# A change to a kernel

A Trainium2 kernel in raw Bass. Each change is traced through the code before it is run; then its result is given, and at the end why.

## The inputs

From the reference program:

~~~python
D_MODEL = 1024
BATCH = 1
SEQ = 1024
DEPTH = 1
SSM_WIDTH = D_MODEL // 2
SSM_GROUP = 16
SSM_GROUPS = SSM_WIDTH // SSM_GROUP
SSM_STATE = 64
SSM_CHUNK_MAX = 512
DT_MIN = 1e-3
DT_MAX = 1e-1
ATTN_HEADS = 8
HEAD_DIM = 64
ATTN_WIDTH = ATTN_HEADS * HEAD_DIM
IDX_HEADS = 8
IDX_DIM = 64
IDX_SCALE = (IDX_HEADS * IDX_DIM) ** -0.5
TOPK_MAX = 256
Q_BLOCK = 128
RMS_EPS = 1e-6
IN_WIDTHS = (
    SSM_WIDTH,
    SSM_WIDTH,
    ATTN_WIDTH,
    HEAD_DIM,
    HEAD_DIM,
    ATTN_WIDTH,
    IDX_HEADS * IDX_DIM,
    IDX_DIM,
    IDX_HEADS,
    D_MODEL,
    D_MODEL,
)
IN_COLS = sum(IN_WIDTHS)
IN_SPLITS = tuple(int(s) for s in np.cumsum(IN_WIDTHS)[:-1])
D_MIX = 2 * D_MODEL
D_ATT = D_MIX // 2
ATT_HEAD_DIM = 64
ATT_HEADS = D_ATT // ATT_HEAD_DIM
ATT_STEPS = 128
DILATIONS = (1, 4, 16)
D_SSM = D_MIX - D_ATT
SSM_HEAD_DIM = 64
SSM_HEADS = D_SSM // SSM_HEAD_DIM
SSM_GROUPS_2 = 2
SSM_STATE_2 = 128
CONV_WIDTH = 4
CHUNK = 128
NORM_EPS = 1e-5
def setup_inputs(seed=0):
    out = dict(first_inputs(seed))
    for name, value in second_inputs(seed + 1).items():
        if name != "x":
            out[name + "_2"] = value
    return out
def setup_inputs(seed=0):
    import zlib
    import numpy as np
    out = dict(_drawn_inputs(seed))
    spreads = {}
    factors = {'norm_g': 8.0,
     'b_mod': 8.0,
     'a_re': 64.0,
     'a_im': 64.0,
     'b_re': 64.0,
     'b_im': 64.0,
     'c_re': 64.0,
     'c_im': 64.0,
     'log_dt': 64.0,
     'b_glu': 50.274,
     'conv_b_2': 3.46,
     'ln_b_2': 2.676}
    for name, (base, spread) in spreads.items():
        noise = np.random.default_rng([zlib.crc32(name.encode()), seed]).standard_normal(out[name].shape)
        drawn = base * np.exp(spread * noise) if base else spread * noise
        out[name] = __import__('jax').numpy.asarray(drawn.astype(out[name].dtype))
    for name, factor in factors.items():
        out[name] = (out[name] * factor).astype(out[name].dtype)
    return out
~~~

## The kernel

This version passes the check below. Parts that the changes do not touch are left out, as marked.

~~~python
from contextlib import ExitStack
import numpy as np
import concourse.bass as bass
from concourse import mybir
F32 = mybir.dt.float32
BF16 = mybir.dt.bfloat16
ALU = mybir.AluOpType
ACT = mybir.ActivationFunctionType
AX_X = mybir.AxisListType.X
P = 128
SEQ = 1024
D = 1024
KD = D // P
NT = SEQ // P
# ... lines 15 to 23 left out
DH = 64
# ... lines 25 to 28 left out
NORM_EPS = 1e-5
HEADS2 = 16
CHUNK = 128
# ... lines 32 to 57 left out
def weight_plan():
    loads = ["mod0", "mod1", "mod2", "mod3", "small", "qi", "xa", "za", "glu", "ga0", "ga1", "ao", "q", "zb",
             "gb0", "gb1", "bo", "gate0", "gate1", "out0", "out1", "dt", "xbc0", "xbc1", "xbc2", "zs0", "zs1"]
    loads += [f"pair{j}" for j in range(8)] + [f"wo{j}" for j in range(4)]
    return loads
LOADS = weight_plan()
def unit_plan():
    count = {"small": 6, "glu": 16, "ao": 16, "bo": 16, "dt": 1, "gate0": 1, "gate1": 1}
    for n in range(4):
        count[f"mod{n}"] = 1
        count[f"wo{n}"] = 4
    units, first = [], {}
# ... lines 70 to 75 stand in the diff
SPLIT_LOADS = [n for n in LOADS if n not in WHOLE]
LOW, HIGH = 0, 1
PRODUCTS = ((LOW, HIGH), (HIGH, LOW), (HIGH, HIGH))
WIDE_BANKS = 4
# ... lines 80 to 86 stand in the diff
            return v
    return None
def layer_kernel(nc, x, loads, params, consts, rows, alibi, out, x2_dram):
    ctx = ExitStack()
    with ctx:
        def sb(name, shape):
            return ctx.enter_context(nc.sbuf_tensor(name, shape, F32))
        def sem(name):
            return ctx.enter_context(nc.semaphore(name))
        W = sb("W", [P, 2, LOADW])
        hT = sb("hT", [P, KD, SEQ])
# ... lines 98 to 101 left out
        ps = ctx.enter_context(nc.psum_tensor("ps", [P, 8, BANK], F32))
        def area(a, n, pattern=None, **k):
            v = arena[:, a:a + n]
            return v.rearrange(pattern, **k) if pattern else v
        def par(name):
            return pk[:, PARAMS[name]]
# ... lines 108 to 121 left out
        def little(n, pattern=None, **k):
            v = small[:, cursor[0]:cursor[0] + n]
            cursor[0] += n
            return v.rearrange(pattern, **k) if pattern else v
        ident, tri, ones = con("ident"), con("tri"), con("ones")
# ... lines 127 to 136 left out
        vw = area(10752, 1024, "p (t c) -> p t c", t=NT)
# ... lines 138 to 157 left out
        Z = area(0, 8192, "p (t d) -> p t d", t=NT)
        xs = area(8192, 8192, "p (t d) -> p t d", t=NT)
        mixS = area(8192, 8192, "p (f t) -> p f t", f=KD)
        BTf = area(16384, 2048, "p (g t) -> p g t", g=2)
        CTf = area(18432, 2048, "p (g t) -> p g t", g=2)
        Btok = area(20480, 2048, "p (t g n) -> p t g n", t=NT, g=2)
# ... lines 164 to 176 stand in the diff
        pq = [area(16384 + 4096 * s, 1024) for s in range(2)]
# ... lines 178 to 183 stand in the diff
        nlog = area(30720, 1024)
        res = area(0, 8192, "p (t d) -> p t d", t=NT)
        lng = area(24576, 1024)
        lnb = area(25600, 1024)
        at1 = dict(sbuf=[area(28160 + 1024 * s, 1024) for s in range(2)],
                   pt=[area(30208 + 512 * s, 512) for s in range(2)])
        at2 = dict(sbuf=[area(26624 + 1024 * s, 1024) for s in range(2)],
                   pt=[area(28672 + 512 * s, 512) for s in range(2)])
# ... lines 192 to 197 stand in the diff
        shf = little(8)
        gam = little(8)
        half_pi = little(1)
        dts, ard, aid, kk, th, r1, r2 = (little(16) for _ in range(7))
        pw = little(160, "p (r k g) -> p r k g", r=2, k=5)
        coef = little(32, "p (r g) -> p r g", r=2)
        frac = little(16)
        rho = little(16)
        mx = little(8)
        mneg4 = little(4)
        den = little(128)
        rden = little(16)
        modv = little(16)
        dtr, dtv, adt, cst, ecs, dte, ctot = (little(128) for _ in range(7))
        aexp = little(16)
        nmu = little(8)
# ... lines 214 to 216 left out
        s_unit = sem("unit_multiplied")
        s_free = sem("unit_evacuated")
# ... lines 219 to 222 left out
        s_zero = sem("key_halves_zeroed")
        s_h2 = sem("second_hT_high")
        s_mixh = {n: sem(f"{n}_mix_high") for n in ("ssm", "att")}
# ... lines 226 to 251 left out
        s_row = sem("rows_loaded")
# ... lines 253 to 258 left out
        s_dtv = sem("dt_vector")
        s_dta = sem("dt_scalar")
        s_conv = sem("channels_convolved")
        s_silu = sem("channels_activated")
        s_ct = sem("channels_transposed")
        s_xs = sem("channels_placed")
        s_cum = sem("decay_sums_made")
        s_cume = sem("decay_sums_copied")
        s_csb = sem("decay_rows_made")
        s_dif = sem("decay_rows_read")
        s_xg = sem("scaled_inputs_ready")
        s_dec = sem("decays_ready")
        s_mt = sem("masked_products_ready")
# ... lines 272 to 277 stand in the diff
        s_zs = sem("pair_gate_ready")
        s_ln = [sem(f"layernorm_{w}") for w in ("sum", "mean", "squares", "var", "root", "row")]
        s_out = sem("output_stored")
        s_att = [{w: sem(f"att{b}_{w}") for w in ("scores", "biased", "exp", "transposed", "copied", "weighted",
# ... lines 282 to 289 stand in the diff
        items2 = [(h, i, i, h) for h in range(HEADS2) for i in range(NT)]
        def groups_of(items):
            n, out_ = 0, []
            for it in items:
                blocks, mine = it[2] + 1, []
                for b in range(0, blocks, 4):
                    mine.append((n, b, min(4, blocks - b)))
                    n += 1
# ... lines 298 to 304 stand in the diff
                if n >= 2:
                    sp.wait_ge(s_unit, unit_end(LOADS[n - 2]))
                nc.sync.dma_start(W[:, n % 2, :], loads[n]).then_inc(s_w[n % 2], 16)
            nc.sync.dma_start(pk[:], params).then_inc(s_par, 16)
            load(0)
# ... lines 310 to 312 left out
            for n in range(1, len(LOADS)):
                load(n)
        @block.gpsimd
        def _(pool):
            chain = [0]
            def link(ins):
                chain[0] += 1
                ins.then_inc(s_g, 1)
                pool.wait_ge(s_g, chain[0])
            def mult(o, a, b):
                return nc.gpsimd.tensor_tensor(o, a, b, ALU.mult)
            def split(name):
                n = LOADS.index(name)
                pool.wait_ge(s_w[n % 2], 16 * (n // 2 + 1))
                w = W[:, n % 2, :]
                nc.gpsimd.tensor_tensor(low(w), w, high(w), ALU.subtract).then_inc(s_pack, 1)
                pool.wait_ge(s_pack, SPLIT_LOADS.index(name) + 1)
            nc.gpsimd.memset(kT1[64:128, :], 0.0).then_inc(s_zero, 1)
            nc.gpsimd.memset(kiT[64:128, :], 0.0).then_inc(s_zero, 1)
            nc.gpsimd.memset(kT1_odd[0:64, :], 0.0).then_inc(s_zero, 1)
            nc.gpsimd.memset(kiT_odd[0:64, :], 0.0).then_inc(s_zero, 1)
# ... lines 334 to 337 left out
            for b in range(4):
# ... lines 339 to 371 left out
                nc.gpsimd.tensor_tensor(sinT, cosT, sinT, ALU.subtract).then_inc(s_turn, 1)
                pool.wait_ge(s_turn, b + 1)
            for c in range(8):
# ... lines 375 to 377 left out
                pool.wait_ge(s_free, FIRST["glu"] + 2 * c + 2)
# ... lines 379 to 381 left out
            for i in range(16):
                pool.wait_ge(s_free, FIRST["ao"] + i + 1)
# ... lines 384 to 386 left out
            for i in range(16):
                pool.wait_ge(s_free, FIRST["bo"] + i + 1)
# ... lines 389 to 391 left out
                nc.gpsimd.tensor_tensor(m, m, tmp[i % 4], ALU.add).then_inc(s_comb, 1)
# ... lines 393 to 398 left out
            nc.gpsimd.dma_start(bgate, rows[0]).then_inc(s_row, 16)
            nc.gpsimd.dma_start(frow, rows[1]).then_inc(s_row, 16)
            pool.wait_ge(s_gate, 1)
            pool.wait_ge(s_xr, 16)
            for i in range(16):
                pool.wait_ge(s_free, FIRST["out0"] + i + 1)
                cols = slice((i // 8) * 512, (i // 8) * 512 + 512)
                link(mult(tmp[i % 4], tmp[i % 4], gate[:, cols]))
                nc.gpsimd.tensor_tensor(XR[:, i % 8, cols], XR[:, i % 8, cols], tmp[i % 4], ALU.add).then_inc(s_comb, 1)
                pool.wait_ge(s_comb, 41 + i)
            nc.gpsimd.dma_start(dist, alibi[0]).then_inc(s_alibi, 16)
            nc.gpsimd.dma_start(nlog, alibi[1]).then_inc(s_alibi, 16)
            split("dt")
            split("xbc0")
            for t in range(NT):
                pool.wait_ge(s_x2, t + 1)
                nc.gpsimd.dma_start(x2_dram[t], XR[:, t, :]).then_inc(s_x2st, 16)
            for name in ("xbc1", "xbc2", "zs0", "zs1", "pair0", "pair1"):
                split(name)
# ... lines 418 to 426 stand in the diff
            for j in range(8):
                pool.wait_ge(s_free, FIRST[f"pair{j}"] + 8)
                z_ = YA[:, :, j * P:(j + 1) * P]
                t_ = zt.rearrange("p (t c) -> p t c", t=NT)
                link(mult(t_, t_, z_))
                nc.gpsimd.tensor_tensor(z_, z_, t_, ALU.add).then_inc(s_zs, 1)
                pool.wait_ge(s_zs, j + 1)
                split(f"pair{j + 2}" if j < 6 else f"wo{j - 6}")
            pool.wait_ge(s_nrm["att"][4], 16)
            pool.wait_ge(s_x2st, 16 * NT)
            nc.gpsimd.dma_start(res[:], x2_dram.rearrange("t p d -> p t d")).then_inc(s_xr, 16)
            nc.gpsimd.dma_start(lng, rows[2]).then_inc(s_row, 16)
            nc.gpsimd.dma_start(lnb, rows[3]).then_inc(s_row, 16)
            split("wo2")
            split("wo3")
            for t in range(NT):
                pool.wait_ge(s_ln[5], t + 1)
                nc.gpsimd.dma_start(out[t * P:(t + 1) * P, :], res[:, t, :]).then_inc(s_out, 16)
            pool.wait_ge(s_out, 16 * NT)
        @block.tensor
        def _(pe):
            mm = nc.tensor.matmul
            def operands(name, i):
# ... lines 450 to 480 left out
                if name in ("out0", "out1", "zs0", "zs1"):
                    src = mT if name[0] == "o" else hT
                    return KD, [(full, lambda k: acts(src, k, i * P, P), lambda k: weights(KD, k, 0, 512))]
                if name == "dt":
                    return KD, [(slice(t * 16, t * 16 + 16), lambda k, t=t: acts(hT, k, t * P, P),
                                 lambda k: weights(KD, k, 0, 16)) for t in range(NT)]
                if name[:4] == "pair" and i >= 4:
                    return KD, [(slice(j * 256, j * 256 + 256), lambda k, t=2 * (i - 4) + j: acts(hT, k, t * P, P),
                                 lambda k: weights(KD, k, 256, 256)) for j in range(2)]
                if name[:2] == "wo":
                    return 16, [(slice(j * 256, j * 256 + 256),
# ... lines 492 to 512 stand in the diff
                            if len(right.shape) == 3:
                                o = o.rearrange("p (a b) -> p a b", a=right.shape[1])
                            last = mm(o, left, right, start=(k == 0), stop=(k == steps - 1))
                            continue
# ... lines 517 to 523 stand in the diff
            def turn_tiles(src, made, read, count0=0):
                for n in range(16):
                    k, half = n // 2, n % 2
                    if n >= 4:
                        pe.wait_ge(read, n - 3)
                    for j in range(4):
# ... lines 530 to 536 stand in the diff
                    outer, inner, i, _ = items[n]
                    pe.wait_ge(sems["copied"], g + 1)
                    if b0 == 0 and inner == 0 and outer >= 2:
                        pe.wait_ge(sems["read"], outer - 1)
                    pt = tiles["pt"][g % 2]
                    for j in range(nb):
                        last = mm(ps[:, 6 + outer % 2, inner * DH:(inner + 1) * DH], pt[:, j * P:(j + 1) * P],
                                  v_of(items[n], b0 + j), start=(b0 + j == 0), stop=(b0 + j == i))
                    last.then_inc(sems["weighted"], 1)
                for n in range(len(items) + 1):
                    if n < len(items):
                        i = items[n][2]
                        if n >= 1:
                            pe.wait_ge(sems["biased"], n)
                        q, k = q_of(items[n]), k_of(items[n])
                        keys = P * (i + 1)
                        for a in range(0, keys, BANK):
# ... lines 554 to 559 stand in the diff
                            if g >= 2:
                                pe.wait_ge(sems["copied"], g - 1)
                            for j in range(nb):
                                last = nc.tensor.transpose(ps[:, 4 + g % 2, j * P:(j + 1) * P],
                                                           tiles["sbuf"][(n - 1) % 2][:, (b0 + j) * P:(b0 + j + 1) * P],
                                                           ident)
                            last.then_inc(sems["transposed"], 1)
                            if pending is not None:
                                weigh(pending)
                            pending = (n - 1, g, b0, nb)
                    if extra is not None:
                        extra(n)
                weigh(pending)
# ... lines 573 to 581 left out
            pe.wait_ge(s_free, unit_end("qi"))
# ... lines 583 to 596 left out
            pe.wait_ge(s_free, unit_end("xa"))
# ... lines 598 to 637 left out
            pe.wait_ge(s_free, unit_end("zb"))
            pe.wait_ge(s_ysm, 4)
            def y_turn(n):
# ... lines 641 to 647 left out
                                                   ytile[:, (i % 2) * 512 + j * P:(i % 2) * 512 + (j + 1) * P], ident)
                    last.then_inc(s_att[0]["yT"], 1)
# ... lines 650 to 656 stand in the diff
            units("gb1")
            units("bo")
            units("gate0")
            units("gate1")
            pe.wait_ge(s_comb, 40)
            units("out0")
            units("out1")
# ... lines 664 to 667 left out
            def turn_channels(ct):
                pe.wait_ge(s_silu, ct + 1)
                src = cxs[ct % 2] if ct < 8 else BTf[:, ct - 8, :]
# ... lines 671 to 676 left out
            for ct in range(CONV_TILES):
                for half in range(2):
# ... lines 679 to 724 stand in the diff
                      lambda it: (pk_odd if it[3] % 2 else pkT)[(it[3] // 2) % 2],
                      lambda it, b: pv_[(it[3] // 2) % 2][:, b, DH * (it[3] % 2):DH * (it[3] % 2) + DH],
                      at2, next_pair)
            pe.wait_ge(s_nrm["att"][3], NT)
            turn_tiles(YA, s_nrm["att"][4], s_nrm["att"][5])
            pe.wait_ge(s_nrm["att"][5], 16)
            for j in range(4):
                units(f"wo{j}")
        @block.scalar
        def _(act):
            A = nc.scalar.activation
            chain = [0]
            def link(ins):
                chain[0] += 1
                ins.then_inc(s_a, 1)
                act.wait_ge(s_a, chain[0])
            def evac(u):
                name, i = UNITS[u]
                act.wait_ge(s_unit, u + 1)
# ... lines 744 to 748 left out
                elif name == "small" and i < 4:
                    even, odd = (kT1, kT1_odd) if i < 2 else (kiT, kiT_odd)
                    if i == 0:
                        act.wait_ge(s_zero, 4)
# ... lines 753 to 796 left out
                elif name[:4] == "pair":
# ... lines 798 to 802 left out
                    if i == 0 and j == 0:
                        act.wait_ge(s_zero, 8)
# ... lines 805 to 815 left out
                last.then_inc(s_free, 1)
            def evacs(name):
                for u in range(FIRST[name], unit_end(name)):
                    evac(u)
            def squares(src, sem_, junk):
                for t in range(NT):
                    last = A(junk(t), src[:, t, :], ACT.Square, accum_out=ss[:, t:t + 1])
                    if t < NT - 1 and junk(t) is junk(t + 1):
                        link(last)
                last.then_inc(sem_, 1)
# ... lines 826 to 830 left out
            def attention(sems, items, groups, tiles, extra=None):
                for n in range(len(items) + 1):
                    if n < len(items):
                        keys = P * (items[n][2] + 1)
                        act.wait_ge(sems["biased"], n + 1)
                        t = tiles["sbuf"][n % 2][:, 0:keys]
                        outer, inner = items[n][0], items[n][1]
                        if outer >= 2 and inner == 0:
                            act.wait_ge(sems["read"], outer - 1)
                        A(t, t, ACT.Exp, bias=mneg4[:, n % 4:n % 4 + 1], scale=-1.0,
                          accum_out=den[:, (outer % 2) * 8 + inner:(outer % 2) * 8 + inner + 1]).then_inc(sems["exp"], 1)
                    if extra is not None:
                        extra(n)
            act.wait_ge(s_par, 32)
            A(csil, par("c"), ACT.Silu).then_inc(s_csil, 1)
# ... lines 846 to 848 left out
            A(rs, rs, ACT.Sqrt).then_inc(s_root, 1)
            A(dts, par("ldt"), ACT.Exp).then_inc(s_prm, 1)
# ... lines 851 to 856 left out
            A(rho, ard, ACT.Exp, scale=4.0).then_inc(s_prm, 1)
            A(th, th, ACT.Sin)
            A(r2, r2, ACT.Sin, scale=-1.0, bias=half_pi).then_inc(s_prm, 1)
# ... lines 860 to 868 left out
            for b in range(4):
# ... lines 870 to 878 left out
                A(TP.rearrange("p g m -> p (g m)"), ps[:, 6, :], ACT.Copy).then_inc(s_ste, 1)
# ... lines 880 to 909 left out
            A(rs, rs, ACT.Sqrt).then_inc(s_root, 1)
# ... lines 911 to 915 left out
            act.wait_ge(s_dtv, 1)
            link(A(dtv, dtv, ACT.Exp, scale=-1.0))
            A(aexp, par("alog"), ACT.Exp)
            A(dtv, dtv, ACT.Ln, bias=1.0).then_inc(s_dta, 1)
            def activate(ct):
# ... lines 921 to 923 left out
                dst = cxs[ct % 2] if ct < 8 else (BTf[:, ct - 8, :] if ct < 10 else CTf[:, ct - 10, :])
                A(dst, acc[ct % 2], ACT.Silu, bias=par("convb")[:, ct:ct + 1]).then_inc(s_silu, 1)
            for ct in range(CONV_TILES):
                for half in range(2):
                    evac(FIRST["xbc0"] + 2 * ct + half)
                if ct >= 1:
# ... lines 930 to 975 stand in the diff
            V = nc.vector
            def link(ins):
                chain[0] += 1
                ins.then_inc(s_v, 1)
                dve.wait_ge(s_v, chain[0])
            def mult(o, a, b):
                return V.tensor_tensor(o, a, b, ALU.mult)
            def norm_scale(squares_in, mean_out, root_in, eps):
                dve.wait_ge(squares_in[0], squares_in[1])
                V.tensor_scalar(rs, ss, 1.0 / D, eps, ALU.mult, ALU.add).then_inc(mean_out, 1)
                dve.wait_ge(root_in[0], root_in[1])
                link(V.reciprocal(rs, rs))
            def attention(sems, items, groups, tiles, bias_of, close):
                def copies(n):
                    for g, b0, nb in groups[n]:
                        dve.wait_ge(sems["transposed"], g + 1)
                        if g >= 2:
                            dve.wait_ge(sems["weighted"], g - 1)
                        V.tensor_copy(tiles["pt"][g % 2][:, 0:nb * P], ps[:, 4 + g % 2, 0:nb * P])\
                            .then_inc(sems["copied"], 1)
                for n in range(len(items) + 2):
                    if n < len(items):
                        dve.wait_ge(sems["scores"], n + 1)
                        if n >= 2:
                            dve.wait_ge(sems["transposed"], groups[n - 2][-1][0] + 1)
                        keys = P * (items[n][2] + 1)
                        V.tensor_tensor_reduce(tiles["sbuf"][n % 2][:, 0:keys],
                                               ps[:, 2:4, :].rearrange("p a b -> p (a b)")[:, 0:keys], bias_of(items[n]),
                                               1.0, BIG, ALU.add, ALU.min,
                                               mneg4[:, n % 4:n % 4 + 1]).then_inc(sems["biased"], 1)
                    if 1 <= n <= len(items):
                        copies(n - 1)
                    if n >= 2 and items[n - 2][1] == 7:
                        outer = items[n - 2][0]
                        dve.wait_ge(sems["weighted"], groups[n - 2][-1][0] + 1)
                        r8 = rden[:, (outer % 2) * 8:(outer % 2) * 8 + 8]
                        link(V.reciprocal(r8, den[:, (outer % 2) * 8:(outer % 2) * 8 + 8]))
                        close(outer, ps[:, 6 + outer % 2, :].rearrange("p (a d) -> p a d", a=8),
                              r8.unsqueeze(2).to_broadcast([P, 8, DH]))
# ... lines 1015 to 1017 left out
            for t in range(NT):
                V.tensor_scalar(XR0[:, t, :], XR0[:, t, :], rs[:, t:t + 1], None, ALU.mult).then_inc(s_xn, 1)
            dve.wait_ge(s_free, 4)
# ... lines 1021 to 1023 left out
            for n in range(16):
                k = n // 2
                dve.wait_ge(s_xt, n + 1)
                V.tensor_scalar(hT[:, k, (n % 2) * 512:(n % 2) * 512 + 512], ps[:, 4 + n % 4, :], sc1[:, k:k + 1],
                                shf[:, k:k + 1], ALU.mult, ALU.add).then_inc(s_ht, 1)
# ... lines 1029 to 1087 left out
            for i in range(2, NT):
                for h in range(HEADS1):
# ... lines 1090 to 1094 left out
                    else:
                        dve.wait_ge(s_ixa, n)
                        V.scalar_tensor_tensor(sc_at(i), relu_sl[n % 2][:, 0:keys], w, sc_at(i), ALU.mult,
                                               ALU.add).then_inc(s_ixa, 1)
# ... lines 1099 to 1105 left out
            for b in range(4):
# ... lines 1107 to 1148 left out
                V.tensor_tensor(gr, by_pair(rot_a), by_pair(rot_b), ALU.subtract).then_inc(s_hout, 1)
# ... lines 1150 to 1176 left out
            dve.wait_ge(s_free, unit_end("gate1"))
            dve.wait_ge(s_row, 32)
            V.tensor_tensor(gate, gate, bgate, ALU.add).then_inc(s_gate, 1)
# ... lines 1180 to 1185 left out
            for n in range(16):
                dve.wait_ge(s_h2, n + 1)
                v = hT[:, n // 2, (n % 2) * 512:(n % 2) * 512 + 512]
                V.tensor_tensor(low(v), ps[:, 4 + n % 4, :], high(v), ALU.subtract).then_inc(s_ht2, 1)
            for s in range(2):
                link(V.memset(raw[s][:, 0:3], 0.0))
            dve.wait_ge(s_free, unit_end("dt"))
# ... lines 1193 to 1195 left out
            V.tensor_tensor(dtv, dtv, dtr, ALU.max).then_inc(s_dtv, 1)
# ... lines 1197 to 1199 left out
            V.tensor_scalar(adt, adt, -1.0, None, ALU.mult).then_inc(s_dtv, 2)
# ... lines 1201 to 1205 left out
            for ct in range(CONV_TILES):
                dve.wait_ge(s_free, FIRST["xbc0"] + 2 * ct + 2)
                if ct >= 2:
                    dve.wait_ge(s_silu, ct - 1)
                a = acc[ct % 2]
                link(V.tensor_scalar(a, raw[ct % 2][:, 0:1024], par("convw")[:, 4 * ct:4 * ct + 1], None, ALU.mult))
                for w in range(1, 4):
                    ins = V.scalar_tensor_tensor(a, raw[ct % 2][:, w:w + 1024],
                                                 par("convw")[:, 4 * ct + w:4 * ct + w + 1], a, ALU.mult, ALU.add)
# ... lines 1215 to 1218 left out
                if ct >= 2:
                    place(ct - 2)
            dve.wait_ge(s_conv, CONV_TILES)
# ... lines 1222 to 1260 stand in the diff
                    V.tensor_scalar(src[:, t, :], src[:, t, :], rs[:, t:t + 1], None, ALU.mult).then_inc(sems[3], 1)
                for n in range(16):
                    dve.wait_ge(high_done, n + 1)
                    v = dst[:, n // 2, (n % 2) * 512:(n % 2) * 512 + 512]
                    V.scalar_tensor_tensor(low(v), ps[:, 4 + n % 4, :], gains[:, n // 2:n // 2 + 1], high(v),
                                           ALU.mult, ALU.subtract).then_inc(sems[5], 1)
            norm_rows(Z, mixS, par("ssmg"), s_nrm["ssm"], s_mixh["ssm"])
            dve.wait_ge(s_alibi, 32)
            def bias2(it):
                h, i = it[3], it[2]
                t = TB[h % 2]
                if it[1] == 0:
                    link(V.scalar_tensor_tensor(t, dist, SLOPES[h], nlog, ALU.mult, ALU.add))
                return t[:, 896 - P * i:1024]
            def close2(h, o, r):
                j = h // 2
                dve.wait_ge(s_zs, j + 1)
                y = YA[:, :, h * DH:(h + 1) * DH]
                link(mult(y, o, y))
                mult(y, y, r).then_inc(s_att[1]["read"], 1)
# ... lines 1281 to 1286 stand in the diff
                dve.wait_ge(s_unit, u + 1)
# ... lines 1288 to 1304 stand in the diff
    def tiles(w, cols=None):
        k = w.shape[0] // P
        o = np.zeros((P, k, LOADW // k), np.float32)
# ... lines 1308 to 1315 left out
    q2, k2, v2, z2, zs2, xbc2, dt2 = np.split(w_in2, np.cumsum([1024, 1024, 1024, 1024, 1024, 1536]), axis=1)
# ... lines 1317 to 1388 left out
~~~

## The check

Each version is built for the chip and then run in the instruction-level simulator with its race detector on. The run must end, and the outputs must be finite and agree with the reference within bounds. A version can fail by a data race, a semaphore race, a deadlock, NaN or inf, wrong values, a read of memory that it has not written, or a refusal by the build. The simulator fills memory that was never written with NaN and refuses most reads of bytes that still belong to an earlier tile.

## Change 1, to the kernel above

~~~diff
--- before.py
+++ after.py
@@ -70,6 +70,9 @@
     for name in LOADS:
         first[name] = len(units)
         units += [(name, i) for i in range(count.get(name, 8))]
+    a = first["zs0"]
+    units[a:a + 16] = [(f"zs{m % 2}", m // 2) for m in range(16)]
+    first["zs1"] = a + 1
     return units, first
 UNITS, FIRST = unit_plan()
 WHOLE = set(LOADS[:LOADS.index("dt")])
@@ -80,7 +83,7 @@
 PAIR0 = FIRST["pair0"]
 PAIR_END = FIRST["wo0"]
 def unit_bank(u):
-    return u % 2 if PAIR0 <= u < PAIR_END else u % WIDE_BANKS
+    return u % 2 if FIRST["zs0"] <= u < PAIR_END else u % WIDE_BANKS
 def bank_before(u):
     for v in range(u - 1, -1, -1):
         if unit_bank(v) == unit_bank(u):
@@ -164,13 +167,11 @@
         raw = [area(22528 + 1028 * s, 1028) for s in range(2)]
         acc = [area(24584 + 1024 * s, 1024) for s in range(2)]
         cxs = [area(26632 + 1024 * s, 1024) for s in range(2)]
-        dif = area(22528, 1024, "p (h l) -> p h l", h=8)
-        dif_flat = dif.rearrange("p h l -> p (h l)")
-        dec = area(23552, 1024, "p (h l) -> p h l", h=8)
-        xg = area(24576, 1024)
-        xgd = area(25600, 1024)
+        decay = [area(22528 + 1024 * s, 1024, "p (h l) -> p h l", h=8) for s in range(2)]
+        xg = [area(24576 + 512 * s, 512) for s in range(2)]
+        xgd = [area(25600 + 512 * s, 512) for s in range(2)]
         hst = area(26624, 1024)
-        cbm = area(27648, 128)
+        cbm = [area(27648, 128), area(29312, 128)]
         yt = area(27776, 1024)
         yt2 = area(28800, 512)
         YA = area(0, 8192, "p (t d) -> p t d", t=NT)
@@ -178,6 +179,7 @@
         pkT = [area(17408 + 4096 * s, 1024) for s in range(2)]
         pv_ = [area(18432 + 4096 * s, 1024, "p (t c) -> p t c", t=NT) for s in range(2)]
         pk_odd = [area(19456 + 4096 * s, 1024) for s in range(2)]
+        pkt8 = area(8192, 8192, "p (t d) -> p t d", t=NT)
         mixA = area(16384, 8192, "p (f t) -> p f t", f=KD)
         TB = [area(24576 + 1024 * s, 1024) for s in range(2)]
         dist = area(29696, 1024)
@@ -192,6 +194,7 @@
         zt = little(1024)
         kT1_odd = zt
         ss = little(8)
+        ss2 = little(8)
         rs = little(8)
         csil = little(8)
         sc1 = little(8)
@@ -272,6 +275,7 @@
         s_yd = sem("chunk_outputs_made")
         s_yo = sem("chunk_outputs_read")
         s_st = sem("state_zeroed")
+        s_gated = sem("chunks_gated")
         s_nrm = {n: [sem(f"{n}_{w}") for w in ("squares", "mean", "root", "scaled", "transposed", "placed")]
                  for n in ("ssm", "att")}
         s_alibi = sem("alibi_loaded")
@@ -282,8 +286,7 @@
                                                   "read", "yT", "yT_used")} for b in (1, 2)]
         block = ctx.enter_context(nc.Block())
         def unit_end(name):
-            n = LOADS.index(name)
-            return FIRST[LOADS[n + 1]] if n + 1 < len(LOADS) else len(UNITS)
+            return max(u for u, (load, _) in enumerate(UNITS) if load == name) + 1
         def sc_at(i):
             return SC[:, 64 * i * (i + 1):64 * i * (i + 1) + P * (i + 1)]
         items1 = [(i, h, i, h) for i in range(NT) for h in range(HEADS1)]
@@ -298,7 +301,6 @@
                 out_.append(mine)
             return out_
         groups1, groups2 = groups_of(items1), groups_of(items2)
-        PAIR_UNIT_STEPS = range(0, 16, 2)
         @block.sync
         def _(sp):
             def load(n):
@@ -418,9 +420,10 @@
             for m in range(16):
                 pool.wait_ge(s_dec, m + 1)
                 pool.wait_ge(s_dif, m + 1)
-                mult(dec, dec, cbm.unsqueeze(1).to_broadcast([P, 8, CHUNK])).then_inc(s_mt, 1)
+                d = decay[m % 2]
+                mult(d, d, cbm[m % 2].unsqueeze(1).to_broadcast([P, 8, CHUNK])).then_inc(s_mt, 1)
                 pool.wait_ge(s_mt, m + 1)
-            pool.wait_ge(s_nrm["ssm"][5], 16)
+            pool.wait_ge(s_yd, 16)
             for s in range(2):
                 nc.gpsimd.memset(pkT[s][64:128, :], 0.0).then_inc(s_zero, 1)
                 nc.gpsimd.memset(pk_odd[s][0:64, :], 0.0).then_inc(s_zero, 1)
@@ -492,21 +495,26 @@
                                  lambda k, t=2 * i + j: acts(mixA if k < 8 else mixS, k % 8, t * P, P),
                                  lambda k: weights(16, k, 0, 256)) for j in range(2)]
                 return KD, [(full, lambda k: weights(KD, k, (i // 2) * P, P), lambda k: acts(hT, k, half, 512))]
-            def unit(u):
+            def unit(u, share=None):
                 name, i = UNITS[u]
                 n = LOADS.index(name)
                 whole = name in WHOLE
-                if i == 0:
+                if i == 0 and share != 1:
                     if whole:
                         pe.wait_ge(s_w[n % 2], 16 * (n // 2 + 1))
                     else:
                         pe.wait_ge(s_pack, SPLIT_LOADS.index(name) + 1)
                 before = bank_before(u)
-                if before is not None:
+                if before is not None and share != 1:
                     pe.wait_ge(s_free, before + 1)
                 steps, pieces = operands(name, i)
+                some = range(steps)
+                if share is not None and len(pieces) == 1:
+                    some = some[:steps // 2] if share == 0 else some[steps // 2:]
+                elif share is not None:
+                    pieces = pieces[:len(pieces) // 2] if share == 0 else pieces[len(pieces) // 2:]
                 for cols, lhs, rhs in pieces:
-                    for k in range(steps):
+                    for k in some:
                         left, right = lhs(k), rhs(k)
                         o = ps[:, unit_bank(u), cols]
                         if whole:
@@ -517,7 +525,8 @@
                         for a, b in PRODUCTS:
                             last = mm(o, left[:, :, a], right[:, :, b], start=(k == 0 and (a, b) == PRODUCTS[0]),
                                       stop=(k == steps - 1 and (a, b) == PRODUCTS[-1]))
-                last.then_inc(s_unit, 1)
+                if share != 0:
+                    last.then_inc(s_unit, 1)
             def units(name):
                 for u in range(FIRST[name], unit_end(name)):
                     unit(u)
@@ -530,7 +539,7 @@
                         last = nc.tensor.transpose(ps[:, 4 + n % 4, j * P:(j + 1) * P],
                                                    src[:, 4 * half + j, k * P:(k + 1) * P], ident)
                     last.then_inc(made, 1)
-            def attention(sems, items, groups, q_of, k_of, v_of, tiles, extra=None):
+            def attention(sems, items, groups, q_of, k_of, v_of, tiles, filler=None, extra=None):
                 pending = None
                 def weigh(pend):
                     n, g, b0, nb = pend
@@ -554,6 +563,8 @@
                             e = min(a + BANK, keys)
                             last = mm(ps[:, 2 + a // BANK, 0:e - a], q, k[:, a:e], start=True, stop=True)
                         last.then_inc(sems["scores"], 1)
+                    if filler is not None:
+                        filler(n)
                     if n >= 1:
                         pe.wait_ge(sems["exp"], n)
                         for g, b0, nb in groups[n - 1]:
@@ -650,7 +661,7 @@
             attention(s_att[0], items1, groups1,
                       lambda it: qT1[:, it[3] // 2, it[2] * P:(it[2] + 1) * P],
                       lambda it: kT1_odd if it[3] % 2 else kT1,
-                      lambda it, b: vw[:, b, 0:DH], at1, y_turn)
+                      lambda it, b: vw[:, b, 0:DH], at1, None, y_turn)
             y_turn(65)
             pe.wait_ge(s_att[0]["yT_used"], 8)
             units("gb0")
@@ -679,46 +690,51 @@
                     unit(FIRST["xbc0"] + 2 * ct + half)
                 if 2 <= ct < 12:
                     turn_channels(ct - 2)
-            units("zs0")
-            units("zs1")
             pe.wait_ge(s_dtv, 3)
             pe.wait_ge(s_xs, 10)
-            mm(ps[:, 6, 0:128], tri, adt, start=True, stop=True)
-            mm(ps[:, 6, 128:256], ones, adt, start=True, stop=True).then_inc(s_cum, 1)
+            mm(ps[:, 7, 0:128], tri, adt, start=True, stop=True)
+            mm(ps[:, 7, 128:256], ones, adt, start=True, stop=True).then_inc(s_cum, 1)
             def decay_rows(m):
                 c, g = m // 2, m % 2
                 if m:
                     pe.wait_ge(s_dif, m)
                 for h in range(8):
                     a = adt[:, c * 16 + g * 8 + h:c * 16 + g * 8 + h + 1].to_broadcast([P, P])
-                    mm(ps[:, h // 4, (h % 4) * P:(h % 4 + 1) * P], a, tri, start=True, stop=True)
-                mm(ps[:, 2, 0:P], BTf[:, g, c * P:(c + 1) * P], CTf[:, g, c * P:(c + 1) * P], start=True,
+                    mm(ps[:, 2 + h // 4, (h % 4) * P:(h % 4 + 1) * P], a, tri, start=True, stop=True)
+                mm(ps[:, 4, 0:P], BTf[:, g, c * P:(c + 1) * P], CTf[:, g, c * P:(c + 1) * P], start=True,
                    stop=True).then_inc(s_csb, 1)
-            pe.wait_ge(s_free, unit_end("zs1"))
+            pe.wait_ge(s_free, FIRST["zs0"])
             pe.wait_ge(s_silu, 12)
             pe.wait_ge(s_st, 1)
+            pe.wait_ge(s_dtv, 4)
             decay_rows(0)
+            unit(FIRST["zs0"])
             for m in range(16):
                 c, g = m // 2, m % 2
                 if m + 1 < 16:
                     decay_rows(m + 1)
+                    unit(FIRST["zs0"] + m + 1)
                 pe.wait_ge(s_mt, m + 1)
                 pe.wait_ge(s_xg, m + 1)
                 if m:
                     pe.wait_ge(s_yo, m)
                 for h in range(8):
-                    mm(ps[:, 3, h * DH:(h + 1) * DH], dec[:, h, :], xg[:, h * DH:(h + 1) * DH], start=True, stop=True)
-                mm(ps[:, 4, :], CTf[:, g, c * P:(c + 1) * P], hst[:, g * 512:g * 512 + 512], start=True, stop=True)
-                mm(ps[:, 5, :], Btok[:, c, g, :], xgd[:, 0:512], start=True, stop=True).then_inc(s_yd, 1)
+                    mm(ps[:, 5, h * DH:(h + 1) * DH], decay[m % 2][:, h, :], xg[m % 2][:, h * DH:(h + 1) * DH],
+                       start=True, stop=True)
+                mm(ps[:, 6, :], CTf[:, g, c * P:(c + 1) * P], hst[:, g * 512:g * 512 + 512], start=True, stop=True)
+                mm(ps[:, 7, :], Btok[:, c, g, :], xgd[m % 2], start=True, stop=True).then_inc(s_yd, 1)
+            for u in range(FIRST["pair0"], FIRST["pair0"] + 4):
+                unit(u)
             pe.wait_ge(s_yo, 16)
             pe.wait_ge(s_nrm["ssm"][3], NT)
             turn_tiles(Z, s_nrm["ssm"][4], s_nrm["ssm"][5])
             pe.wait_ge(s_nrm["ssm"][5], 16)
-            units("pair0")
+            for u in range(FIRST["pair0"] + 4, unit_end("pair0")):
+                unit(u)
             def next_pair(n):
                 j, step = n // 16 + 1, n % 16
-                if j < 8 and step in PAIR_UNIT_STEPS:
-                    unit(FIRST[f"pair{j}"] + PAIR_UNIT_STEPS.index(step))
+                if j < 8:
+                    unit(FIRST[f"pair{j}"] + step // 2, step % 2)
             pe.wait_ge(s_free, unit_end("pair0"))
             attention(s_att[1], items2, groups2,
                       lambda it: pq[(it[3] // 2) % 2][:, it[2] * P:(it[2] + 1) * P],
@@ -930,46 +946,46 @@
                     activate(ct - 1)
             activate(CONV_TILES - 1)
             act.wait_ge(s_x2st, 16 * NT)
-            evacs("zs0")
-            evacs("zs1")
             act.wait_ge(s_cum, 1)
-            A(cst, ps[:, 6, 0:128], ACT.Copy)
-            A(ctot, ps[:, 6, 128:256], ACT.Exp)
-            A(ecs, ps[:, 6, 0:128], ACT.Exp).then_inc(s_cume, 1)
+            A(cst, ps[:, 7, 0:128], ACT.Copy)
+            A(ctot, ps[:, 7, 128:256], ACT.Exp)
+            A(ecs, ps[:, 7, 0:128], ACT.Exp).then_inc(s_cume, 1)
             act.wait_ge(s_dtv, 4)
             A(dte, dte, ACT.Exp).then_inc(s_cume, 1)
             for m in range(16):
                 act.wait_ge(s_dif, m + 1)
-                if m:
-                    act.wait_ge(s_yd, m)
-                A(dec[:], dif[:], ACT.Exp).then_inc(s_dec, 1)
-            act.wait_ge(s_yo, 16)
-            squares(Z, s_nrm["ssm"][0], lambda t: dif_flat)
+                A(decay[m % 2], decay[m % 2], ACT.Exp).then_inc(s_dec, 1)
+                evac(FIRST["zs0"] + m)
+            junk = decay[0].rearrange("p h l -> p (h l)")
+            act.wait_ge(s_gated, 1)
+            squares(Z, s_nrm["ssm"][0], lambda t: junk)
             act.wait_ge(s_nrm["ssm"][1], 1)
             A(rs, rs, ACT.Sqrt).then_inc(s_nrm["ssm"][2], 1)
+            act.wait_ge(s_zero, 8)
+            for u in range(FIRST["pair0"], FIRST["pair0"] + 4):
+                evac(u)
             high_tiles(mixS, par("ssmg"), s_nrm["ssm"][4], s_mixh["ssm"])
             act.wait_ge(s_nrm["ssm"][5], 16)
-            evacs("pair0")
+            for u in range(FIRST["pair0"] + 4, unit_end("pair0")):
+                evac(u)
             def next_pair(n):
                 j, step = n // 16 + 1, n % 16
-                if j < 8 and step in PAIR_UNIT_STEPS:
-                    evac(FIRST[f"pair{j}"] + PAIR_UNIT_STEPS.index(step))
+                if j < 8 and step % 2:
+                    evac(FIRST[f"pair{j}"] + step // 2)
             attention(s_att[1], items2, groups2, at2, next_pair)
             act.wait_ge(s_att[1]["read"], 16)
             squares(YA, s_nrm["att"][0], lambda t: mixA[:, t, :])
             act.wait_ge(s_nrm["att"][1], 1)
             A(rs, rs, ACT.Sqrt).then_inc(s_nrm["att"][2], 1)
             high_tiles(mixA, par("attg"), s_nrm["att"][4], s_mixh["att"])
-            act.wait_ge(s_free, len(UNITS))
             for t in range(NT):
-                last = A(hT[:, t, :], res[:, t, :], ACT.Copy, accum_out=ss[:, t:t + 1])
-            last.then_inc(s_ln[0], 1)
-            act.wait_ge(s_ln[1], 1)
-            for t in range(NT):
-                last = A(mixA[:, t, :], res[:, t, :], ACT.Square, bias=nmu[:, t:t + 1], accum_out=ss[:, t:t + 1])
-            last.then_inc(s_ln[2], 1)
-            act.wait_ge(s_ln[3], 1)
-            A(rs, rs, ACT.Sqrt).then_inc(s_ln[4], 1)
+                act.wait_ge(s_free, len(UNITS) - 3 + t // 2)
+                A(hT[:, t, :], res[:, t, :], ACT.Copy, accum_out=ss[:, t:t + 1]).then_inc(s_ln[0], 1)
+                act.wait_ge(s_ln[1], t + 1)
+                A(pkt8[:, t, :], res[:, t, :], ACT.Square, bias=nmu[:, t:t + 1],
+                  accum_out=ss2[:, t:t + 1]).then_inc(s_ln[2], 1)
+                act.wait_ge(s_ln[3], t + 1)
+                A(rs[:, t:t + 1], rs[:, t:t + 1], ACT.Sqrt).then_inc(s_ln[4], 1)
         @block.vector
         def _(dve):
             chain = [0]
@@ -1222,39 +1238,47 @@
             dve.wait_ge(s_silu, CONV_TILES)
             V.memset(hst, 0.0).then_inc(s_st, 1)
             dve.wait_ge(s_cume, 1)
-            V.tensor_tensor(dte, ps[:, 6, 128:256], cst, ALU.subtract).then_inc(s_dtv, 1)
+            V.tensor_tensor(dte, ps[:, 7, 128:256], cst, ALU.subtract).then_inc(s_dtv, 1)
             dve.wait_ge(s_cume, 2)
-            dve.wait_ge(s_silu, 12)
+            def heads(v):
+                return v.rearrange("p (h d) -> p h d", h=8)
+            def per_head(v, m, w=DH):
+                at_ = (m // 2) * 16 + (m % 2) * 8
+                return v[:, at_:at_ + 8].unsqueeze(2).to_broadcast([P, 8, w])
+            def decay_inputs(m):
+                c, g = m // 2, m % 2
+                dve.wait_ge(s_csb, m + 1)
+                if m >= 2:
+                    dve.wait_ge(s_yd, m - 1)
+                d = decay[m % 2]
+                link(V.tensor_tensor(d, ps[:, 2:4, :].rearrange("p a (h l) -> p (a h) l", h=4),
+                                     per_head(cst, m, CHUNK), ALU.subtract))
+                V.tensor_scalar(d, d, 0.0, None, ALU.min)
+                mult(cbm[m % 2], ps[:, 4, 0:P], tri).then_inc(s_dif, 1)
+                x_ = xs[:, c, g * 512:g * 512 + 512]
+                link(mult(heads(xg[m % 2]), heads(x_), per_head(dtv, m)))
+                mult(heads(xgd[m % 2]), heads(xg[m % 2]), per_head(dte, m)).then_inc(s_xg, 1)
+            decay_inputs(0)
             for m in range(16):
                 c, g = m // 2, m % 2
-                hs = slice(c * 16 + g * 8, c * 16 + g * 8 + 8)
-                def per_head(v, w=DH):
-                    return v[:, hs].unsqueeze(2).to_broadcast([P, 8, w])
-                def heads(v):
-                    return v.rearrange("p (h d) -> p h d", h=8)
-                dve.wait_ge(s_csb, m + 1)
-                if m:
-                    dve.wait_ge(s_dec, m)
-                    dve.wait_ge(s_mt, m)
-                link(V.tensor_tensor(dif, ps[:, 0:2, :].rearrange("p a (h l) -> p (a h) l", h=4), per_head(cst, CHUNK),
-                                     ALU.subtract))
-                V.tensor_scalar(dif[:], dif[:], 0.0, None, ALU.min)
-                mult(cbm, ps[:, 2, 0:P], tri).then_inc(s_dif, 1)
+                if m + 1 < 16:
+                    decay_inputs(m + 1)
                 x_ = xs[:, c, g * 512:g * 512 + 512]
-                link(mult(heads(xg[:, 0:512]), heads(x_), per_head(dtv)))
-                mult(heads(xgd[:, 0:512]), heads(xg[:, 0:512]), per_head(dte)).then_inc(s_xg, 1)
+                y = yt[:, 0:512]
+                link(mult(heads(yt2), heads(x_), par("dskip2")[:, g * 8:g * 8 + 8].unsqueeze(2).to_broadcast([P, 8, DH])))
                 dve.wait_ge(s_yd, m + 1)
-                y = yt[:, 0:512]
-                link(mult(heads(y), heads(ps[:, 4, :]), per_head(ecs)))
-                mult(heads(yt2), heads(x_), par("dskip2")[:, g * 8:g * 8 + 8].unsqueeze(2).to_broadcast([P, 8, DH]))
-                link(V.tensor_tensor(y, y, ps[:, 3, :], ALU.add))
+                H = hst[:, g * 512:g * 512 + 512]
+                mult(heads(H), heads(H), per_head(ctot, m))
+                V.tensor_tensor(yt2, yt2, ps[:, 5, :], ALU.add)
+                link(mult(heads(y), heads(ps[:, 6, :]), per_head(ecs, m)))
+                V.tensor_tensor(H, H, ps[:, 7, :], ALU.add).then_inc(s_yo, 1)
                 link(V.tensor_tensor(y, y, yt2, ALU.add))
+                dve.wait_ge(s_free, FIRST["zs0"] + m + 1)
                 z_ = Z[:, c, g * 512:g * 512 + 512]
-                mult(z_, z_, y)
-                H = hst[:, g * 512:g * 512 + 512]
-                link(mult(heads(H), heads(H), per_head(ctot)))
-                V.tensor_tensor(H, H, ps[:, 5, :], ALU.add).then_inc(s_yo, 1)
-            dve.wait_ge(s_yo, 16)
+                if m < 15:
+                    link(mult(z_, z_, y))
+                else:
+                    mult(z_, z_, y).then_inc(s_gated, 1)
             def norm_rows(src, dst, gains, sems, high_done):
                 norm_scale((sems[0], 1), sems[1], (sems[2], 1), NORM_EPS)
                 for t in range(NT):
@@ -1281,6 +1305,17 @@
             attention(s_att[1], items2, groups2, at2, bias2, close2)
             norm_rows(YA, mixA, par("attg"), s_nrm["att"], s_mixh["att"])
             dve.wait_ge(s_xr, 32)
+            def row_norm(t):
+                dve.wait_ge(s_ln[0], t + 1)
+                V.tensor_scalar(nmu[:, t:t + 1], ss[:, t:t + 1], -1.0 / D, None, ALU.mult).then_inc(s_ln[1], 1)
+                dve.wait_ge(s_ln[2], t + 1)
+                V.tensor_scalar(rs[:, t:t + 1], ss2[:, t:t + 1], 1.0 / D, NORM_EPS, ALU.mult, ALU.add)\
+                    .then_inc(s_ln[3], 1)
+                dve.wait_ge(s_ln[4], t + 1)
+                link(V.reciprocal(rs[:, t:t + 1], rs[:, t:t + 1]))
+                link(V.tensor_scalar(res[:, t, :], res[:, t, :], nmu[:, t:t + 1], rs[:, t:t + 1], ALU.add, ALU.mult))
+                link(mult(res[:, t, :], res[:, t, :], lng))
+                V.tensor_tensor(res[:, t, :], res[:, t, :], lnb, ALU.add).then_inc(s_ln[5], 1)
             for u in range(FIRST["wo0"], len(UNITS)):
                 name, i = UNITS[u]
                 j = int(name[2])
@@ -1288,17 +1323,13 @@
                 v = res[:, 2 * i:2 * i + 2, j * 256:(j + 1) * 256]
                 V.scalar_tensor_tensor(v, v, ALPHA, ps[:, unit_bank(u), :].rearrange("p (t c) -> p t c", t=2),
                                        ALU.mult, ALU.add).then_inc(s_free, 1)
-            dve.wait_ge(s_ln[0], 1)
-            V.tensor_scalar(nmu, ss, -1.0 / D, None, ALU.mult).then_inc(s_ln[1], 1)
-            dve.wait_ge(s_ln[2], 1)
-            V.tensor_scalar(rs, ss, 1.0 / D, NORM_EPS, ALU.mult, ALU.add).then_inc(s_ln[3], 1)
-            dve.wait_ge(s_ln[4], 1)
-            link(V.reciprocal(rs, rs))
-            dve.wait_ge(s_row, 64)
-            for t in range(NT):
-                link(V.tensor_scalar(res[:, t, :], res[:, t, :], nmu[:, t:t + 1], rs[:, t:t + 1], ALU.add, ALU.mult))
-                link(mult(res[:, t, :], res[:, t, :], lng))
-                V.tensor_tensor(res[:, t, :], res[:, t, :], lnb, ALU.add).then_inc(s_ln[5], 1)
+                if u == FIRST["wo0"]:
+                    dve.wait_ge(s_row, 64)
+                if j == 3 and i >= 1:
+                    row_norm(2 * i - 2)
+                    row_norm(2 * i - 1)
+            row_norm(6)
+            row_norm(7)
 def arrange(inputs):
     a = {k: np.asarray(v) for k, v in inputs.items()}
     w_in, w_in2 = a["w_in"][0], a["w_in_2"][0]
~~~

### Trace

1. Diff, in order.
 - `unit_plan`: the 16 zs units alternate zs0, zs1; `FIRST["zs1"] = a + 1`.
 - `unit_bank`: zs units now use banks 0 and 1.
 - Arena: `decay[2]`, `xg[2]`, `xgd[2]`, `cbm[2]`; `pkt8 = area(8192, 8192)`; new `ss2`; new semaphore `s_gated`.
 - `unit_end` becomes the largest unit index of a load, plus 1.
 - Pool: the masked product uses slot m % 2; the key-half memsets wait for `s_yd` 16.
 - PE: `unit` takes `share`; attention gains `filler`; the decay sums go to bank 7, decay rows to 2 to 4, outputs to 5 to 7; zs units sit inside the chunk loop; four pair0 units move earlier.
 - ACT: zs evacuations sit inside the chunk loop; per-row layernorm with junk in `hT` and `pkt8`.
 - DVE: `decay_inputs` is one chunk ahead; the gate product waits on `s_free`; `row_norm` is interleaved with the wo3 evacuations.

2. Unit indices. Let a = `FIRST["zs0"]`. Unit a + m belongs to zs(m % 2), index m // 2. The last zs0 unit is m = 14 and the last zs1 unit is m = 15. So `unit_end("zs0")` = a + 15 and `unit_end("zs1")` = a + 16. Before the change `unit_end("zs0")` was a + 8. `FIRST["pair0"]` stays a + 16. Operand index i = m // 2 selects token tile c for the 512 columns of half g, matching `Z[:, c, g*512...]`.

3. Who uses `unit_end`? The sync loader: `sp.wait_ge(s_unit, unit_end(LOADS[n - 2]))`, then the DMA into `W[:, n % 2, :]`. Counting LOADS from 0: dt is 21, xbc0 to xbc2 are 22 to 24, zs0 is 25, zs1 is 26, pair0 is 27 and pair1 is 28. zs0 and zs1 load after xbc1 and xbc2 respectively, which raises no issue. The load of pair0 (n = 27, slot 1) waits for `s_unit` >= a + 15; pair1 (slot 0) waits for a + 16. That protects the weight slots correctly, since zs0 is read up to m = 14. The question becomes who waits for pair0's load.

4. Pool order, printed and unchanged by the diff: `for name in ("xbc1", "xbc2", "zs0", "zs1", "pair0", "pair1"): split(name)`, and only afterwards `for m in range(16): pool.wait_ge(s_dec, m + 1) ... .then_inc(s_mt, 1)`. `split("pair0")` executes `pool.wait_ge(s_w[1], 16 * (27 // 2 + 1))` = 224. Odd loads 1 to 25 give 13 × 16 = 208. The missing 16 come only from load 27. Thus Pool makes no `s_mt` increment until `s_unit` reaches a + 15.

5. Can PE bring `s_unit` to a + 15 without `s_mt`? After the xbc units `s_unit` = a. PE waits `s_free` a, `s_silu` 12, `s_st` 1, `s_dtv` 4, then runs `decay_rows(0)` and unit a, so `s_unit` = a + 1. Trip m = 0: `decay_rows(1)` waits `s_dif` 1, given by `decay_inputs(0)`; unit a + 1 runs, `s_unit` = a + 2. Next comes `pe.wait_ge(s_mt, 1)`. Unit a + 2 is in trip m = 1, behind that wait. PE stops with `s_unit` = a + 2.

6. Is there another producer of `s_mt`, or another place where `s_w[1]` rises? The only increment of `s_mt` in the printed lines is Pool's masked product; `s_w` rises in `load`, and sync itself is blocked in the wait for a + 15. The cycle is PE (`s_mt` 1), Pool (`s_w[1]` 224), sync (`s_unit` a + 15), PE. In the old code PE ran `units("zs0")` and `units("zs1")` fully before the chunk loop, so `s_unit` was a + 16 before any `s_mt` wait. That removed pair of lines carried the ordering.

7. Does the prefix leading there stop earlier? `s_dtv`: 1, plus 2, plus 1 for `dte` = 4. DVE's `dte` waits `s_cume` 1, which ACT gives after `s_cum` 1, which PE gives from bank 7. PE then waits for 4, so the read of bank 7 has finished. ACT's `s_x2st` wait is served because Pool issues those stores before the six-name split loop. Splits of xbc1 to zs1 need loads whose preceding units PE can complete: zs0 waits for xbc1's end, zs1 for xbc2's end, both ahead of the chunk loop. No cycle here.

8. Prefix banks. Decay rows in banks 2 and 3 follow `s_free` >= a, so all xbc evacuations are done; bank 4 was used by the channel turns, with `s_xs` 10 waited for. zs units a and a + 1 use banks 0 and 1; the `bank_before` scan finds the latest earlier unit under the same mapping, and `s_free` a covers it. Their evacuation is by ACT after `s_dec`; DVE gives `s_dif` 1 and 2 without Pool. `decay_inputs(1)` waits only `s_csb` 2. These close.

9. Prefix memory. `decay[0]` and `decay[1]` cover 22528 to 24575, over raw (ending 24583); DVE is raw's reader and has waited for `s_conv` and `s_silu`. `xg` and `xgd` cover 24576 to 26623, over acc, whose ACT reads ended by `s_silu` 12. `cbm[1]` is 29312 to 29439, directly after `yt2` (ends 29311) and below `dist` at 29696. `hst` is zeroed before `s_st`. `link` orders the subtraction before the clamp.

10. Later text, briefly. In the tail, ACT writes `pkt8[:, t, :]` once `s_ln[1]` t + 1 arrives. For t = 0 that is after wo3's unit 1 is evacuated. `pkt8` occupies 8192 to 16383, which is exactly `mixS`. PE's wo3 units 2 and 3 still read `acts(mixA if k < 8 else mixS, ...)`, feature tile 0, tokens 512 to 1023, inside `pkt8[:, 0, :]`. PE waits only for `s_free` of the unit four earlier, so nothing orders this. It would be a data race with possibly wrong sums, but it lies past the stopped point.

11. Half-unit filler: step 0 issues half the work of a pair unit, step 1 the rest with the increment, and ACT evacuates at odd steps. Eight units over 16 steps agree. The key-half memset of `pk_odd[1]` (23552 to 24575) over `decay[1]` follows `s_yd` 16, so PE's reads are over.

12. Weighing. The semaphore cycle of steps 4 to 6 holds on every schedule and is reached in chunk 0; the `pkt8` over `mixS` race stands far behind it and would need the run to get there. The forecast is a deadlock: PE at `s_mt` 1, Pool at pair0's weight load, sync at `unit_end("zs0")`.

Verdict before the run: it deadlocks (chance of passing: 2 in 100).

### Result

The version deadlocked.

~~~text
DeadlockException: Deadlock detected!
simulate(): machine quiescent with 23 timeline(s) still parked — deadlock:
  core 0 I-109: parked on SemWait { wait: SyncWait { sync_type: semaphore, id: 104, ant_name: Some("unit_multiplied"), wait_mode: sem_ge_imm, wait_value: Some(188), wait_reg: None }, receive_overhead_ns: 0 }
  core 0 I-12583: parked on SemWait { wait: SyncWait { sync_type: semaphore, id: 156, ant_name: Some("decay_rows_read"), wait_mode: sem_ge_imm, wait_value: Some(3), wait_reg: None }, receive_overhead_ns: 8 }
  core 0 I-15434: parked on SemWait { wait: SyncWait { sync_type: semaphore, id: 160, ant_name: Some("chunk_outputs_made"), wait_mode: sem_ge_imm, wait_value: Some(1), wait_reg: None }, receive_overhead_ns: 7 }
[cut]
~~~

## Trying a fix

Steps 4 to 6 found it: `unit_multiplied` 188 is 173 + 15, sync's wait; `decay_rows_read` 3 is ACT's and `chunk_outputs_made` 1 DVE's, both downstream. The message is cut. Splitting pair0 and pair1 after Pool's masked products breaks the cycle. Step 10's race is mended too, with `hT` as junk.

~~~diff
--- before.py
+++ after.py
@@ -180,5 +180,4 @@
         pv_ = [area(18432 + 4096 * s, 1024, "p (t c) -> p t c", t=NT) for s in range(2)]
         pk_odd = [area(19456 + 4096 * s, 1024) for s in range(2)]
-        pkt8 = area(8192, 8192, "p (t d) -> p t d", t=NT)
         mixA = area(16384, 8192, "p (f t) -> p f t", f=KD)
         TB = [area(24576 + 1024 * s, 1024) for s in range(2)]
@@ -416,5 +415,5 @@
                 pool.wait_ge(s_x2, t + 1)
                 nc.gpsimd.dma_start(x2_dram[t], XR[:, t, :]).then_inc(s_x2st, 16)
-            for name in ("xbc1", "xbc2", "zs0", "zs1", "pair0", "pair1"):
+            for name in ("xbc1", "xbc2", "zs0", "zs1"):
                 split(name)
             for m in range(16):
@@ -424,4 +423,6 @@
                 mult(d, d, cbm[m % 2].unsqueeze(1).to_broadcast([P, 8, CHUNK])).then_inc(s_mt, 1)
                 pool.wait_ge(s_mt, m + 1)
+            split("pair0")
+            split("pair1")
             pool.wait_ge(s_yd, 16)
             for s in range(2):
@@ -983,5 +984,5 @@
                 A(hT[:, t, :], res[:, t, :], ACT.Copy, accum_out=ss[:, t:t + 1]).then_inc(s_ln[0], 1)
                 act.wait_ge(s_ln[1], t + 1)
-                A(pkt8[:, t, :], res[:, t, :], ACT.Square, bias=nmu[:, t:t + 1],
+                A(hT[:, t, :], res[:, t, :], ACT.Square, bias=nmu[:, t:t + 1],
                   accum_out=ss2[:, t:t + 1]).then_inc(s_ln[2], 1)
                 act.wait_ge(s_ln[3], t + 1)
~~~

Pool now reaches all 16 masked products without a pair load, so PE finishes the zs units and sync can load pair0 and pair1. The order of `s_pack` counts is unchanged. In `hT` the square follows the copy through `s_ln[0]` and `s_ln[1]`, and PE's last reads of `hT` lie before the wo units. The risk is a hidden fault in the reordered evacuations, whose lines are partly left out. Chance of passing: 80 in 100.

The patched version passed the check.

The run confirms that the patched version ends and agrees with the reference; it was not run on a chip. The patch cures the cycle, since Pool's products no longer stand behind the load of pair0. It gives up splitting pair0 and pair1 ahead of the chunk loop. The `hT` hunk was not tested alone, so the run does not prove that it was needed.

## Why change 1 failed

The rule comes from the code: a queue must not wait for the next load of a weight slot before it gives what the slot's last reader needs. In the passing kernel, `units("zs0")` and `units("zs1")` stood before the chunk loop, so both loads were released without `s_mt`.

A chip would hang too, since the Trainium skill's "Debugging Trainium Hangs" names unsatisfiable semaphore waits as a cause of hangs.

The trace in hindsight. The forecast of a deadlock was right. Steps 3 to 6 decided it, and they hold. Step 8's use of bank 4 by the channel turns rests on left-out lines. The result settles the doubt in step 7: the prefix did reach chunk 0. Step 10's second fault, `pkt8` over `mixS` while wo3's units 2 and 3 may still read it, lay behind the deadlock and was never run. The patched version does not have it, because the squares go to `hT`.

To carry over. When units of two weight loads are interleaved and moved into a loop, recompute when each slot is released, and check that no other queue waits for the next load in that slot before giving what the loop needs to reach the slot's last reader.
